# A change to a kernel

A Trainium2 kernel in raw Bass. Each change is traced through the code before it is run; then its result is given, and at the end why.

## The inputs

From the reference program:

~~~python
D_MODEL = 1024
BATCH = 1
SEQ = 1024
DEPTH = 1
DEC_BATCH = 8
DEC_SEQ = 8
PAST_LEN = 1024
PAGE_SIZE = 128
HEAD_DIM = 64
HEADS_PER_GROUP = 4
GROUPS = ((128, 1), (512, 4), (2048, 16))
N_GROUPS = 3
N_ATT_HEADS = N_GROUPS * HEADS_PER_GROUP
ATT_W = N_ATT_HEADS * HEAD_DIM
ATT_OUT_W = HEADS_PER_GROUP * HEAD_DIM
CONV_W = D_MODEL // 2
CONV_K = 3
D_FF = 4 * D_MODEL
N_BUCKETS = 32
MAX_DISTANCE = 2048
BLOCK = 128
EPS = 1e-6
SCALE = HEAD_DIM ** -0.5
SPLITS = (ATT_W, ATT_W, ATT_W, CONV_W, CONV_W, CONV_W, D_MODEL, D_MODEL)
PROJ_W = 3 * ATT_W + 3 * CONV_W + 2 * D_MODEL
kernel_name = "hybrid_dilated_attn_gated_conv_step"
_drawn_inputs = setup_inputs
def setup_inputs(seed: int = 0) -> dict:
    key = jax.random.key(seed)
    ks = jax.random.split(key, 20)
    f32 = jnp.float32
    n = lambda k, shape, s: jax.random.normal(k, shape, f32) * s
    wb = [min(win, PAST_LEN) for win, _ in GROUPS]
    return {
        "x_prompt": n(ks[0], (BATCH, SEQ, D_MODEL), 1.0),
        "x_sample": n(ks[1], (DEC_BATCH, DEC_SEQ, D_MODEL), 1.0),
        "cache_kv_g0": n(ks[2], (DEPTH, DEC_BATCH, wb[0], 2, HEADS_PER_GROUP, HEAD_DIM), 1.0),
        "cache_kv_g1": n(ks[3], (DEPTH, DEC_BATCH, wb[1], 2, HEADS_PER_GROUP, HEAD_DIM), 1.0),
        "cache_kv_g2": n(ks[4], (DEPTH, DEC_BATCH, wb[2], 2, HEADS_PER_GROUP, HEAD_DIM), 1.0),
        "state_conv": n(ks[5], (DEPTH, DEC_BATCH, CONV_K - 1, CONV_W), 1.0),
        "w_in": n(ks[6], (DEPTH, D_MODEL, PROJ_W), D_MODEL ** -0.5),
        "w_att_out": n(ks[7], (DEPTH, ATT_OUT_W, D_MODEL), ATT_OUT_W ** -0.5),
        "w_conv_out": n(ks[8], (DEPTH, CONV_W, D_MODEL), CONV_W ** -0.5),
        "w_o": n(ks[9], (DEPTH, D_MODEL, D_MODEL), D_MODEL ** -0.5),
        "conv_w": n(ks[10], (DEPTH, CONV_K, CONV_W), CONV_K ** -0.5),
        "conv_b": n(ks[11], (DEPTH, CONV_W), 0.02),
        "rel_bias": n(ks[12], (N_BUCKETS, N_ATT_HEADS), 0.5),
        "norm_mix": 1.0 + n(ks[13], (DEPTH, D_MODEL), 0.05),
        "norm_mlp": 1.0 + n(ks[14], (DEPTH, D_MODEL), 0.05),
        "w_ff1": n(ks[15], (DEPTH, D_MODEL, D_FF), D_MODEL ** -0.5),
        "w_ff2": n(ks[16], (DEPTH, D_FF, D_MODEL), D_FF ** -0.5),
        "norm_final": 1.0 + n(ks[17], (D_MODEL,), 0.05),
    }
def setup_inputs(seed=0):
    import zlib
    import numpy as np
    out = dict(_drawn_inputs(seed))
    spreads = {}
    factors = {'conv_b': 5.296}
    for name, (base, spread) in spreads.items():
        noise = np.random.default_rng([zlib.crc32(name.encode()), seed]).standard_normal(out[name].shape)
        drawn = base * np.exp(spread * noise) if base else spread * noise
        out[name] = __import__('jax').numpy.asarray(drawn.astype(out[name].dtype))
    for name, factor in factors.items():
        out[name] = (out[name] * factor).astype(out[name].dtype)
    return out
~~~

## The kernel

This version passes the check below. Parts that the changes do not touch are left out, as marked.

~~~python
from contextlib import ExitStack
import numpy as np
import concourse.bass as bass
from concourse import mybir
F32 = mybir.dt.float32
F32R = mybir.dt.float32r
ACT = mybir.ActivationFunctionType
ALU = mybir.AluOpType
AX_X = mybir.AxisListType.X
ds = bass.ds
P = 128
D = 1024
KD = D // P
SEQ = 1024
NB_S, T_S = 8, 8
SAMP = NB_S * T_S
TOK = SEQ + SAMP
TILES = 9
GROUPS = ((128, 1), (512, 4), (2048, 16))
NG, NH, HD = 3, 4, 64
ATT_W = NG * NH * HD
GW = NH * HD
# ... lines 23 to 27 left out
SCALE = HD ** -0.5
NEG = -1e30
HUGE = 3e38
CH = ((0, 352), (352, 368), (720, 368))
TABLE = 384
WARM = (28, 2)
# ... lines 34 to 40 stand in the diff
    large = exact + (np.log(np.maximum(n, 1) / exact) / np.log(MAX_DISTANCE / exact)
                     * (N_BUCKETS - exact)).astype(np.int32)
    return np.where(n < exact, n, np.minimum(large, N_BUCKETS - 1))
def bias_selector():
    sel = np.zeros((N_BUCKETS + 1, NG, TABLE), np.float32)
    for g, (win, dil) in enumerate(GROUPS):
# ... lines 47 to 55 left out
def key_products(g, half):
# ... lines 57 to 61 left out
    for n in range(lo, hi):
        wide = n + 1 < hi and prev[n + 1]
        out.append((n, n, 2 if wide else 1))
    return out
class Step:
    def __init__(self, c, *terms):
        self.c, self.terms, self.p = c, terms, c % 2
        self.s, self.before = c, c // 2
        for factor, reg in terms:
            self.s = reg * factor + self.s
            self.before = reg * (factor // 2) + self.before
    def __add__(self, n):
        return Step(self.c + n, *self.terms)
def flat(ap):
    return ap.rearrange("p o t -> p (o t)")
def above_zero(value):
    return not isinstance(value, int) or value > 0
def wait_apart(eng, tab_in, *waits):
    values = [v if isinstance(v, int) else eng.compute_val(v) for _, v in waits]
    eng.wait_ge(tab_in, 16 * 6)
    for (sem, _), value in zip(waits, values):
        if above_zero(value):
            eng.wait_ge(sem, value)
def build(nc, x_p, x_s, ckv, state, w_in, w_att, w_conv, w_o, conv_w, conv_b, rel_bias, g_mix,
# ... lines 86 to 88 left out
    at = lambda name, shape, off, dt=F32: nc.alloc_sbuf_tensor_at(name, list(shape), dt, offset=base + off)
    RA, RB, RC, RW, RD = 0, 69632, 139264, 174080, 198656
    xhi = at("xhi", [P, KD, TOK], RA, F32R)
    xlo = at("xlo", [P, KD, TOK], RA + 34816, F32R)
    mhi = at("mhi", [P, KD, TOK], RA, F32R)
    mlo = at("mlo", [P, KD, TOK], RA + 34816, F32R)
# ... lines 95 to 108 left out
    ident = at("ident", [P, P], RD)
    cT = at("cT", [P, FC * 20], RD + 512)
    g2c = at("g2c", [P, KD], RD + 832)
    ssq = at("ssq", [P, 16], RD + 864)
    rst = at("rst", [P, 5, 16], RD + 928)
    st = at("st", [P, 2, 16], RD + 1248)
# ... lines 115 to 125 stand in the diff
    r2b = at("r2b", [P, TOK], RD + 3008)
    xt = at("xt", [P, TILES, D], RB)
    gb = at("gb", [P, D], RB + 36864)
    junk = at("junk", [P, D], RB + 40960)
    stg = [at(f"stg{p}", [P, TOK], RB + 45056 + 4352 * p) for p in range(2)]
    tm = [at(f"tm{p}", [P, TILES, P], RB + 53760 + 4608 * p) for p in range(2)]
# ... lines 132 to 134 left out
    pS = at("pS", [P, 2, 4, 2 * P], RB + 10240)
    vU = at("vU", [P, 8, P], RB + 18432)
    pT = at("pT", [P, 2, 16 * P], RB + 26624)
    oS = at("oS", [P, SEQ], RB + 43008)
    U = at("U", [P, FC, TOK], RB + 47104)
    z = at("z", [P, TOK], RB + 64512)
# ... lines 141 to 152 stand in the diff
    bb = at("bb", [P, TOK], RB + 47104)
    athi = at("athi", [P, 2, TOK], RB + 52224, F32R)
# ... lines 155 to 162 stand in the diff
    acc = at("acc", [P, 368], RD + 7712)
    yT = at("yT", [P, KD, TOK], RB)
    sqf = [at(f"sqf{p}", [P, TOK], RB + 34816 + 4352 * p) for p in range(2)]
    ssf = at("ssf", [P, TOK], RB + 43520)
    yt = [at(f"yt{p}", [P, D], RB + 47872 + 4096 * p) for p in range(3)]
    one = at("one", [P, 1], RD + 2720)
    gfc = at("gfc", [P, KD], RD + 2752)
    bank = [es.enter_context(nc.psum_tensor(f"bank{i}", [P, 512], F32)) for i in range(8)]
    scratch = lambda name, shape: nc.dram_tensor(name, shape, F32, kind="Internal").ap()
    d_T = scratch("d_T", [3, ATT_W, TOK])
    d_tm = scratch("d_tm", [2, NG, TILES, P, GW])
    d_bt = scratch("d_bt", [12, NG, TABLE])
    d_skew = scratch("d_skew", [12, P * TABLE])
# ... lines 176 to 179 left out
    d_m = scratch("d_m", [KD, P, TOK])
    def sem(name):
        return es.enter_context(nc.semaphore(name))
    w_raw = [sem("weights_in0"), sem("weights_in1")]
    w_hi, w_lo, ready = sem("weights_hi"), sem("weights_lo"), sem("chunk_ready")
    taken = [sem(f"chunk{c}_taken") for c in range(3)]
    id_in, tab_in, gb_in, x_in = sem("identity_in"), sem("tables_in"), sem("g_mix_in"), [sem(f"x_in{t}") for t in range(TILES)]
    relb_one, ssq_one, toe_neg, sbias_neg = sem("mask_row_set"), sem("ssq_set"), sem("toeplitz_masked"), sem("sample_bias_masked")
    bt_pe, bt_a, bt_st, const_d = sem("table_multiplied"), sem("table_copied"), sem("table_stored"), sem("constants_copied")
    toe_in, toe_st, sb_in = sem("toeplitz_in"), sem("toeplitz_stored"), sem("sample_bias_in")
# ... lines 190 to 193 left out
    tm_pe, tm_a, tm_d = sem("token_major_turned"), sem("token_major_by_act"), sem("token_major_by_dve")
    tm_st = [sem("token_major_stored0"), sem("token_major_stored1")]
    u_in, uv_in = sem("pair_in"), sem("pair_values_in")
    s_pe, s_d, s_a = sem("scores"), sem("scores_biased"), sem("scores_exp")
    pt_pe, pt_a, pt_d = sem("probs_turned"), sem("probs_by_act"), sem("probs_by_dve")
    pv_pe, o_a, o_d = sem("values"), sem("out_by_act"), sem("out_by_dve")
    o_st = sem("out_stored")
    cs_d, cs_pe, cs_ev, cs_st = sem("state_gathered"), sem("state_turned"), sem("state_copied"), sem("state_stored")
    z_a, z_d, b_hi, b_lo = sem("z_first_term"), sem("z_terms"), sem("b_hi"), sem("b_lo")
# ... lines 203 to 215 stand in the diff
    gf_in, one_p, yT_d, sqf_a, ssf_p = sem("g_final_in"), sem("one_set"), sem("y_weighted"), sem("y_squares"), sem("y_squares_added")
    yn_pe, yn_d, yr_a = sem("y_norms"), sem("y_rstd"), sem("y_root")
    yt_pe, yt_a, yt_d = sem("y_turned"), sem("y_normed_by_act"), sem("y_normed_by_dve")
    y_st = [sem(f"y_stored{i}") for i in range(3)]
    block = es.enter_context(nc.Block())
    view = lambda w: w.rearrange("(k p) c -> p k c", p=P)
    W_IN, W_CONV, W_ATT, W_O, W_1 = (view(w) for w in (w_in, w_conv, w_att, w_o, w_ff1))
# ... lines 223 to 231 left out
    def col(ap, h, n, lo, hi):
        return ap[:, h, lo:hi] if isinstance(h, int) else flat(ap[:, ds(h, 1), lo:hi])
    def stage_chunk(p, g, c):
        t0, n = CH[c]
# ... lines 236 to 248 left out
    def out_copy(g, half):
        dil = GROUPS[g][1]
        src = bank[5][:, :]
# ... lines 252 to 257 left out
    def _(sp):
        def weights(src, nk, st_):
            if above_zero(st_.s - 1):
                sp.wait_ge(w_lo, st_.s - 1)
            sp.dma_start(wr[st_.p][:, 0:nk, :], src).then_inc(w_raw[st_.p], 16)
        for t in range(TILES):
# ... lines 264 to 267 left out
            if t in (2, 5):
                k = t // 5
                weights(W_IN[:, :, k * P:(k + 1) * P], KD, Step(k))
            if t == 0:
# ... lines 272 to 277 stand in the diff
        sp.dma_start(rows[16:19, :], conv_w[0]).then_inc(tab_in, 16)
        sp.dma_start(rows[19:20, :], conv_b).then_inc(tab_in, 16)
        sp.dma_start(grow[:], g_mlp[0].rearrange("(k p) -> k p", p=P)).then_inc(tab_in, 16)
        for k in range(2, 6):
            weights(W_IN[:, :, k * P:(k + 1) * P], KD, Step(k))
# ... lines 283 to 323 left out
        def key_loads(b):
            sp.dma_start(kvc[:, 0, 0:GW], ckv[0][0, ds(b, 1), :, 0].rearrange("b m h e -> (b m) (h e)")).then_inc(k_in, 16)
            sp.dma_start(kvc[:, 1:5, 0:GW], ckv[1][0, ds(b, 1), :, 0].rearrange("b (m r) h e -> (b m) r (h e)", r=4)).then_inc(k_in, 16)
            far = ckv[2][0, ds(b, 1), :, 0].rearrange("b (m r) h e -> (b m) r (h e)", r=16)
            for q in range(2):
                sp.dma_start(kvc[64 * q:64 * q + 64, 5:9, 0:GW], far[:, 4 * q:4 * q + 4, :]).then_inc(k_in, 16)
        def query_loads(b):
            for h in range(NH):
                half = 64 * (h % 2)
                sp.dma_start(qbd[half:half + 64, h // 2::2, h * T_S:(h + 1) * T_S],
# ... lines 334 to 346 stand in the diff
                             d_O.rearrange("(g q h) e t -> q (h e) g t", g=NG, q=2)[hp, :, :, ds(n * P, P)]).then_inc(cm_in, 16)
                for h2 in range(2):
                    sp.dma_start(cC[64 * h2:64 * h2 + 64, hp, :, :],
                                 bass.AP(d_c.tensor, n * P + (2 * hp + h2) * SEQ, [[0, 64], [NH * SEQ, NG], [1, P]])).then_inc(cm_in, 16)
        conv_weights(0)
        gate_b_weights(0)
# ... lines 353 to 359 stand in the diff
        sp.wait_ge(o_st, 32 * 6)
        for k in range(2):
            for g in range(NG):
                stats = lambda h: ((g * NH + h) * 16 + 8 * k) * P
                dil = GROUPS[g][1]
                run = P // dil
                if g == 0:
                    sp.dma_start(cf[:, 3 * k, :], bass.AP(d_st.tensor, stats(0), [[16 * P, NH], [P, 8], [1, P]])).then_inc(cf_in, 16)
# ... lines 368 to 372 left out
        def sequence_loads(b):
# ... lines 374 to 386 left out
            else:
                wait_apart(sp, tab_in, (cm_d, b * 3 - 3))
            combine_loads(b - 1)
        sequence_loads(1)
# ... lines 391 to 428 stand in the diff
        with nc.allow_non_contiguous_dma(reason="one column per 128 features"):
            sp.dma_start(gfc[:], g_fin.rearrange("(k p) -> p k", p=P)).then_inc(gf_in, 16)
        with sp.Fori(0, 4) as q:
            with sp.Fori(0, 4) as i:
                for p in range(2):
                    weights(W_1[:, :, ds(q * D + i * (2 * P) + p * P, P)], KD, Step(S_MLP + p, (16, q), (2, i)))
# ... lines 435 to 448 left out
    def _(pe):
        def chunk(st_, nk, c, hi, lo, tile_wait=None, k0=0, k1=None):
            if k0 == 0:
                if c == 0:
                    pe.wait_ge(w_lo, st_.s + 1)
                if above_zero(st_.s):
                    pe.wait_ge(taken[c], st_.s)
            t0, n = CH[c]
            for k in range(k0, k1 or nk):
                if tile_wait:
                    tile_wait(k)
                a, b = hi[:, k, t0:t0 + n], lo[:, k, t0:t0 + n]
                pe.matmul(bank[c][:, 0:n], wh[st_.p][:, k, :], a, start=(k == 0), stop=False)
                pe.matmul(bank[c][:, 0:n], wh[st_.p][:, k, :], b, start=False, stop=False)
                last = pe.matmul(bank[c][:, 0:n], wl[st_.p][:, k, :], a, start=False, stop=(k == nk - 1))
            if k1 in (None, nk):
                last.then_inc(ready, 1)
        def late(st_, hi, lo, split, ks):
            def tile(k):
                if k == 0:
                    pe.wait_ge(split, ks[0])
                if k in ks:
                    pe.wait_ge(split, k + 1)
            for c in range(3):
                chunk(st_, KD, c, hi, lo, tile if c == 0 else None, 0, ks[0])
            for c in range(3):
                chunk(st_, KD, c, hi, lo, tile if c == 0 else None, ks[0], KD)
# ... lines 476 to 543 left out
        def turn_probs(g, i, j):
            for p in range(2):
# ... lines 546 to 551 left out
                for n in (2 * j, 2 * j + 1):
# ... lines 553 to 555 left out
                    last = pe.transpose(out[:, c0 + P:c0 + 256], pS[:, p, n % 4, P:2 * P], ident[:])
                last.then_inc(pt_pe, 1)
        def values(g, i, half):
# ... lines 559 to 563 left out
            for n, (key, q0, nq) in enumerate(key_products(g, half)):
                c0 = (2 * key + 1) * P + (q0 - key) * P
                for p in range(2):
                    out = slice(HD * p, HD * p + HD)
                    last = pe.matmul(bank[5][out, (q0 - 4 * half) * P:(q0 - 4 * half + nq) * P], vU[:, key, out],
# ... lines 569 to 573 left out
        def pair(g, i, first=False):
            st0, st1 = (Step(S_PROMPT + 4 * g + p, (2, i)) for p in range(2))
# ... lines 576 to 608 left out
        for g in (1, 2):
            if g == 2:
                pe.wait_ge(cs_d, 2)
                pe.wait_ge(s_d, 64)
                for f in range(FC):
                    last = pe.transpose(bank[3][0:18, f * P:(f + 1) * P], csb[:, f, :], ident[:])
                last.then_inc(cs_pe, 1)
                pe.wait_ge(cs_ev, 1)
            with pe.Fori(0, 2) as i:
                pair(g, i)
        KEYS = [[(0, 1 + n) for n in range(4)], [(0, 5 + n) for n in range(4)],
                [(1, 1 + n) for n in range(4)], [(1, 5 + n) for n in range(4)], [(0, 0), (1, 0)]]
# ... lines 621 to 666 stand in the diff
            if isinstance(b, int):
                for c in range(3):
                    chunk(st0, FC, c, bhi, blo)
                for j in range(5):
                    turn_keys(b, j)
            else:
                turn_keys(b, 0)
                turn_keys(b, 1)
                chunk(st0, FC, 0, bhi, blo)
                turn_sample_out(b - 1)
                turn_keys(b, 2)
                turn_keys(b, 3)
                chunk(st0, FC, 1, bhi, blo)
# ... lines 680 to 690 stand in the diff
        pe.wait_ge(o_a, 6)
        sample(0)
        with pe.Fori(1, NB_S) as b:
            sample(b)
# ... lines 695 to 701 stand in the diff
                pe.wait_ge(res_d, i * 6 + 3 * p)
                for t in range(TILES):
                    w = rows_of(t)
                    last = pe.transpose(bank[3 + t // 4][:, (t % 4) * P:(t % 4) * P + w], xp[p][0:w, t, :], ident[0:w, 0:w])
                    if t in (3, 7, 8):
# ... lines 707 to 718 stand in the diff
            for p in range(2):
                for c in range(3):
                    chunk(Step(S_OUT + p, (2, i)), KD, c, mhi, mlo)
# ... lines 722 to 744 left out
        for c, (t0, n) in enumerate(CH):
# ... lines 746 to 753 left out
        for v in range(TILES):
            pe.matmul(bank[6][0:rows_of(v), v:v + 1], ssf[:, v * P:v * P + rows_of(v)], one[:], start=(v == 0), stop=False,
                      skip_group_check=True)
        for c in range(3):
            pe.wait_ge(taken[c], S_END)
        for t in range(TILES):
            w = rows_of(t)
            pe.wait_ge(yT_d, 3 * KD - 3 + sum((t * P + w) > t0 for t0, _ in CH))
            for half in range(2):
# ... lines 763 to 765 left out
                for k in range(4):
                    last = pe.transpose(bank[n % 6][0:w, k * P:(k + 1) * P], yT[:, 4 * half + k, t * P:t * P + w], ident[:])
                last.then_inc(yt_pe, 1)
            if t == 2:
                pe.wait_ge(sqf_a, KD)
                for v in range(TILES):
                    last = pe.matmul(bank[6][0:rows_of(v), v:v + 1], sqf[1][:, v * P:v * P + rows_of(v)], one[:],
# ... lines 773 to 775 left out
    def _(act):
        def split_hi(st_, nk):
            act.wait_ge(w_raw[st_.p], st_.before * 16 + 16)
            if above_zero(st_.s * 3 - 3):
                act.wait_ge(ready, st_.s * 3 - 3)
            act.activation(wh[st_.p][:, 0:nk, :], wr[st_.p][:, 0:nk, :], ACT.Copy).then_inc(w_hi, 1)
        def chunk_in(st_, c):
            act.wait_ge(ready, st_.s * 3 + (c + 1))
# ... lines 784 to 824 left out
            def part(out):
                return out.rearrange("l b n k h e -> (l b n) k (h e)")[:, ds(i, 1), cols].rearrange("n k c -> n (k c)")
# ... lines 827 to 939 left out
        def keys_act(b, j):
            act.wait_ge(kt_pe, b * 6 + (j + 1))
            if j < 4:
                c0 = P + 512 * (j % 2)
# ... lines 944 to 954 left out
        def sample_out(b):
            act.wait_ge(so_pe, b + 1)
            for h in range(NH):
                half, hp = 64 * (h % 2), h // 2
                act.activation(ats[half:half + 64, hp, ds(b * T_S, T_S)],
                               bank[4][half:half + 64, 32 * hp + 8 * h:32 * hp + 8 * h + 8], ACT.Copy).then_inc(ats_a, 1)
        def sample(b):
            st0 = Step(S_SAMPLE, (2, b))
# ... lines 963 to 967 left out
            act.activation(bb[:, 0:352], bank[0][:, 0:352], ACT.Copy).then_inc(taken[0], 1)
            if above_zero(b):
                sample_out(b - 1)
            keys_act(b, 2)
            keys_act(b, 4)
# ... lines 973 to 982 stand in the diff
                chunk_in(st0 + 1, c)
                act.activation(sg[:, t0:t0 + n], bank[c][:, 0:n], ACT.Sigmoid).then_inc(taken[c], 1)
                if c == 0 and above_zero(b):
                    combined_hi(b - 1)
                if c == 2 and not above_zero(b):
                    coefficients_act()
            act.wait_ge(mb_d, b * 3 + 3)
            act.dma_start(d_m[ds(b, 1)].rearrange("o p t -> (o p) t"), bb[:]).then_inc(m_st, 16)
        sample(0)
# ... lines 992 to 999 stand in the diff
                act.wait_ge(ats_a, 32)
                act.activation(athi[:, :, SEQ:TOK], ats[:], ACT.Copy).then_inc(at_hi, 1)
            if p == 1:
                act.wait_ge(m_st, 16 * NB_S)
                act.wait_ge(at_lo, 9)
            for c, (t0, n) in enumerate(CH):
                chunk_in(st_, c)
# ... lines 1007 to 1026 stand in the diff
                split_hi(st_ + 1, KD)
                for c in range(3):
                    act.wait_ge(taken[c], st_.s + 1)
                act.activation(col(hhi, j, KD, 0, TOK), col(x2, j, KD, 0, TOK), ACT.Copy, scale=g2c[:, ds(j, 1)]).then_inc(h_hi, 1)
                wait_apart(act, tab_in, (sqa_p, j))
                act.activation(sq2[:], col(x2, j, KD, 0, TOK), ACT.Square).then_inc(sq_a, 1)
# ... lines 1033 to 1078 left out
        for t in range(TILES):
# ... lines 1080 to 1083 left out
            act.activation(yt[t % 3][0:w, 0:512], bank[(2 * t) % 6][0:w, :], ACT.Copy,
                           scale=rst[0:w, 4, t:t + 1]).then_inc(yt_a, 1)
    @block.vector
    def _(dve):
        f32 = lambda ap: ap.bitcast(F32)
        def split_lo(st_, nk):
            dve.wait_ge(w_hi, st_.s + 1)
            dve.tensor_tensor(wl[st_.p][:, 0:nk, :], wr[st_.p][:, 0:nk, :], f32(wh[st_.p][:, 0:nk, :]),
                              ALU.subtract).then_inc(w_lo, 1)
        def chunk_in(st_, c):
            dve.wait_ge(ready, st_.s * 3 + (c + 1))
# ... lines 1095 to 1294 left out
        def gated(b, st_, c):
            t0, n = CH[c]
            dve.wait_ge(taken[c], st_.s + 1)
            dve.tensor_tensor(bb[:, t0:t0 + n], bb[:, t0:t0 + n], sg[:, t0:t0 + n], ALU.mult).then_inc(mb_d, 1)
        def sample(b):
            st0 = Step(S_SAMPLE, (2, b))
            split_lo(st0 + 1, KD)
            keys_dve(b, 1)
            keys_dve(b, 3)
            if above_zero(b):
# ... lines 1305 to 1350 stand in the diff
                dve.tensor_tensor(atlo[:, :, SEQ:TOK], ats[:], f32(athi[:, :, SEQ:TOK]), ALU.subtract).then_inc(at_lo, 1)
            for k in range(3):
# ... lines 1353 to 1382 stand in the diff
                j, st_ = i * 2 + p, Step(S_OUT + p, (2, i))
                split_lo(st_ + 1, KD)
                for c, (t0, n) in enumerate(CH):
                    chunk_in(st_, c)
                    x = col(x2, j, KD, t0, t0 + n)
                    dve.tensor_tensor(x, bank[c][:, 0:n], x, ALU.add).then_inc(taken[c], 1)
# ... lines 1389 to 1461 left out
    def _(pool):
# ... lines 1463 to 1471 left out
        for g in range(NG):
            for h in range(NH):
                pool.dma_start(d_skew[g * NH + h].rearrange("(p c) -> p c", c=TABLE),
                             bass.AP(d_bt.tensor, table(g, h), [[0, P], [1, TABLE]])).then_inc(toe_st, 16)
        pool.wait_ge(toe_st, 16 * 12)
        pool.wait_ge(toe_neg, 1)
        for h in range(NH):
            for r in range(2):
                pool.dma_start(toe2[64 * r:64 * r + 64, h, 64 * r:64 * r + 64],
                             bass.AP(d_skew.tensor, (2 * NH + h) * P * TABLE + DIAG0, [[TABLE - 1, 64], [1, 64]])).then_inc(toe_in, 16)
        pool.wait_ge(toe_in, 16 * 8)
# ... lines 1483 to 1513 stand in the diff
        pool.wait_ge(ones_p, 2)
        with pool.Fori(0, KD) as j:
            pool.wait_ge(sq_a, j + 1)
            pool.tensor_tensor(ssqa[:], ssqa[:], sq2[:], ALU.add).then_inc(sqa_p, 1)
# ... lines 1518 to 1550 left out
~~~

## The check

Each version is built for the chip and then run in the instruction-level simulator with its race detector on. The run must end, and the outputs must be finite and agree with the reference within bounds. A version can fail by a data race, a semaphore race, a deadlock, NaN or inf, wrong values, a read of memory that it has not written, or a refusal by the build. The simulator fills memory that was never written with NaN and refuses most reads of bytes that still belong to an earlier tile. The race detector takes semaphore waits and drains, with what follows from them, as order. Queue order serves between TensorE's matmuls and transposes, except in the row-tile case below; on another engine it does not order a compute instruction's write after an earlier compute instruction's read, whatever the distance. It also counts as data races, when nothing orders them, two engines on one PSUM bank and 32-partition quadrant, reads included; two matmuls from different row tiles of one tiling mode into one bank and quadrant; and two Pool instructions in which different Q7 cores both read or both write the same 16 partitions, the cores being counted from each operand's start partition. A wait on an engine's compute instruction covers its earlier compute instructions. Most reads of SBUF or PSUM bytes last written under another tensor's name are refused, padding included.

## Change 1, to the kernel above

~~~diff
--- before.py
+++ after.py
@@ -34,7 +34,7 @@
 DIAG0 = 255
 COL_Q, COL_B, COL_C, COL_H, COL_GA, COL_GB = 0, 2304, 2816, 3328, 3840, 4864
 PROJ_W = 5888
-S_QKV, S_PROMPT, S_SAMPLE, S_GATE, S_MIX, S_OUT, S_MLP, S_END = 0, 18, 30, 46, 54, 62, 70, 134
+S_QKV, S_PROMPT, S_SAMPLE, S_GATE, S_OUT, S_MLP, S_END = 0, 18, 30, 46, 62, 70, 134
 def bucket(dist):
     n = np.asarray(dist)
     exact = N_BUCKETS // 2
@@ -115,11 +115,14 @@
     stT = at("stT", [32, P], RD + 1376)
     us = at("us", [P, NB_S, T_S + 2], RD + 2400)
     csb = at("csb", [P, FC, 18], RD + 2720)
-    bias_s = at("bias_s", [32, 1176], RD + 3008)
+    bias_s = at("bias_s", [P, 296], RD + 3008)
+    fold = at("fold", [P, 32], RD + 4192)
+    al = at("al", [P, 1], RD + 4320)
+    sr = at("sr", [1, 6, P], RD + 4352)
     cst = at("cst", [18, CONV_W], RD + 7712)
     cO = at("cO", [P, 2, NG, P], RD + 7712)
     cC = at("cC", [P, 2, NG, P], RD + 10784)
-    sm = at("sm", [32, 16], RD + 13856)
+    sm = at("sm", [P, 2], RD + 13856)
     ones = at("ones", [P, P], RD + 7712)
     ssqa = at("ssqa", [P, TOK], RD + 8224)
     sq2 = at("sq2", [P, TOK], RD + 3008)
@@ -141,12 +144,12 @@
     kvc = at("kvc", [P, TILES, 2 * GW], RB)
     kTs = at("kTs", [P, 2, TILES * P], RB + 18432)
     cf = at("cf", [32, 18, P], RB + 52224)
-    xs = at("xs", [32, 1176], RB + 27648)
-    pTs = at("pTs", [P, 320], RB + 32384)
-    qbd = at("qbd", [P, 6, 32], RB + 33664)
-    kst = at("kst", [P, 6, T_S], RB + 34432)
-    vn = at("vn", [NG * T_S, GW], RB + 34624)
-    osn = at("osn", [32, GW], RB + 35648)
+    xs = at("xs", [P, 3 * P], RB + 27648)
+    pTs = at("pTs", [P, 3, P], RB + 29184)
+    vx = at("vx", [P, 4, GW], RB + 30720)
+    qbd = at("qbd", [P, 6, 32], RB + 34816)
+    kst = at("kst", [P, 6, T_S], RB + 35584)
+    osn = at("osn", [P, GW], RB + 35776)
     sg = at("sg", [P, TOK], RB + 36864)
     ats = at("ats", [P, 2, SAMP], RB + 41216)
     cS = at("cS", [P, 2, P], RB + 41728)
@@ -155,8 +158,7 @@
     atlo = at("atlo", [P, 2, TOK], RB + 60928, F32R)
     xp = [at(f"xp{p}", [P, TILES, P], RB + 8192 + 4608 * p) for p in range(2)]
     sga = at("sga", [P, KD, TOK], RB + 17408)
-    ml = [at(f"ml{j}", [P, TOK], RB + 4352 * j if j < 2 else RA + 34816 + 4352 * j) for j in range(KD)]
-    mt = [at(f"mt{p}", [P, TOK], RB + 8704 + 4352 * p) for p in range(2)]
+    ml = [at(f"ml{p}", [P, TOK], off) for p, off in enumerate((RB, RD + 3008))]
     hhi = at("hhi", [P, KD, TOK], RB, F32R)
     hlo = at("hlo", [P, KD, TOK], RB + 34816, F32R)
     rel = [at(f"rel{i}", [P, 368], RD + off) for i, off in enumerate((1248, 12576))]
@@ -203,13 +205,15 @@
     cf_in, cf_d, cf_a, cf_st = sem("stats_in"), sem("coef_by_dve"), sem("coef_exp"), sem("coef_stored")
     q_zero, k_in, q_in, v_in = sem("q_zeroed"), sem("sample_keys_in"), sem("sample_queries_in"), sem("sample_values_in")
     kt_pe, kt_a, kt_d = sem("keys_turned"), sem("keys_by_act"), sem("keys_by_dve")
-    xq_pe, xq_d, xq_a, rl_d = sem("sample_scores"), sem("sample_biased"), sem("sample_exp"), sem("sample_sums")
+    xq_pe, xq_d, xq_a = sem("sample_scores"), sem("sample_biased"), sem("sample_exp")
+    fold_in, nr_pe, nr_d, nr_a = sem("fold_in"), sem("sample_max_row"), sem("sample_max_differences"), sem("sample_group_exp")
+    sr_pe, al_d, al_pe, al_c = sem("sample_sum_row"), sem("sample_weights"), sem("sample_weights_turned"), sem("sample_weights_copied")
     sv_pe, sn_d, so_pe, ats_a = sem("sample_values"), sem("sample_normed"), sem("sample_out_turned"), sem("sample_out")
     mb_d, m_st = sem("gated_convolution"), sem("gates_stored")
     cm_in, cm_d, at_hi, at_lo = sem("combine_in"), sem("combined"), sem("att_hi"), sem("att_lo")
-    res_in, mix_in = [sem("residual_in0"), sem("residual_in1")], [sem(f"mix_in{j}") for j in range(KD)]
+    res_in, mix_in = [sem("residual_in0"), sem("residual_in1")], [sem("mix_in0"), sem("mix_in1")]
     res_pe, res_d = sem("residual_turned"), sem("residual_copied")
-    mt_p, m_hi, m_lo = sem("mixed"), sem("m_hi"), sem("m_lo")
+    m_d, m_hi, m_lo = sem("mixed"), sem("m_hi"), sem("m_lo")
     sq_a, sqa_p, h_hi, h_lo = sem("x2_squares"), sem("squares_added"), sem("h_hi"), sem("h_lo")
     ones_p, n2_pe, r2_d = sem("ones_set"), sem("norm2_sum"), sem("norm2")
     f_rel, f_hi, f_lo, y_d = sem("relu"), sem("f_hi"), sem("f_lo"), sem("mlp_added")
@@ -272,6 +276,8 @@
                 sp.dma_start(ident[:], identity).then_inc(id_in, 16)
             if t == 1:
                 sp.dma_start(gb[:], bass.AP(g_mix.tensor, 0, [[0, P], [1, D]])).then_inc(gb_in, 16)
+        for c in range(4):
+            sp.dma_start(fold[32 * c:32 * c + 32, :], identity[0:32, 0:32]).then_inc(fold_in, 16)
         sp.dma_start(onehot[:], selector).then_inc(tab_in, 16)
         sp.dma_start(relb[0:N_BUCKETS, :], rel_bias).then_inc(tab_in, 16)
         sp.dma_start(rows[0:16, :], state.rearrange("l b k c -> (l b k) c")).then_inc(tab_in, 16)
@@ -334,13 +340,13 @@
                              d_T[0].rearrange("(g h e) t -> h e g t", g=NG, h=NH)[h, :, :, ds(b * T_S + SEQ, T_S)]).then_inc(q_in, 16)
             sp.dma_start(kst[:], d_T[1].rearrange("(j p) t -> p j t", p=P)[:, :, ds(b * T_S + SEQ, T_S)]).then_inc(q_in, 16)
         def value_loads(b):
-            sp.dma_start(kvc[:, 0, GW:2 * GW], ckv[0][0, ds(b, 1), :, 1].rearrange("b m h e -> (b m) (h e)")).then_inc(v_in, 16)
+            sp.dma_start(vx[0:32, :, :], ckv[0][0, ds(b, 1), :, 1].rearrange("b (c r) h e -> (b r) c (h e)", r=32)).then_inc(v_in, 16)
             sp.dma_start(kvc[:, 1:5, GW:2 * GW], ckv[1][0, ds(b, 1), :, 1].rearrange("b (m r) h e -> (b m) r (h e)", r=4)).then_inc(v_in, 16)
             far = ckv[2][0, ds(b, 1), :, 1].rearrange("b (m r) h e -> (b m) r (h e)", r=16)
             for q in range(2):
                 sp.dma_start(kvc[64 * q:64 * q + 64, 5:9, GW:2 * GW], far[:, 4 * q:4 * q + 4, :]).then_inc(v_in, 16)
             for g in range(NG):
-                sp.dma_start(vn[g * T_S:(g + 1) * T_S, :], d_tm[1, g, 8, ds(b * T_S, T_S), :]).then_inc(v_in, 16)
+                sp.dma_start(vx[32:32 + T_S, g, :], d_tm[1, g, 8, ds(b * T_S, T_S), :]).then_inc(v_in, 16)
         def combine_loads(n):
             for hp in range(2):
                 sp.dma_start(cO[:, hp, :, :],
@@ -353,7 +359,7 @@
         sp.wait_ge(s_d, 96)
         sp.wait_ge(pt_pe, 53)
         key_loads(0)
-        sp.wait_ge(q_zero, 1)
+        sp.wait_ge(q_zero, 3)
         query_loads(0)
         value_loads(0)
         sp.wait_ge(z_d, 24)
@@ -391,38 +397,38 @@
         with sp.Fori(2, NB_S) as b:
             sequence_loads(b)
         def gate_a_weights(i, p):
-            weights(W_IN[:, :, ds(i * (2 * P) + (COL_GA + p * P), P)], KD, Step(S_GATE + p, (2, i)))
+            weights(W_IN[:, :, ds(i * (2 * P) + (COL_GA + p * P), P)], KD, Step(S_GATE + 2 * p, (4, i)))
         def residual_loads(i, p):
             if above_zero(i * 6 + 3 * (p - 1)):
                 sp.wait_ge(res_pe, i * 6 + 3 * (p - 1))
             j = i * 2 + p
             sp.dma_start(xp[p][:, 0:8, :], x_p[0].rearrange("(t p) d -> p t d", p=P)[:, :, ds(j * P, P)]).then_inc(res_in[p], 16)
             sp.dma_start(xp[p][0:SAMP, 8, :], xs_dram[:, ds(j * P, P)]).then_inc(res_in[p], 16)
-        def mix_weights(j):
-            weights(W_ATT[:, :, j * P:(j + 1) * P], 2, Step(S_MIX + j))
-        def mix_loads(j):
-            sp.dma_start(ml[j][:], d_m[j]).then_inc(mix_in[j], 16)
+        def mix_weights(i, p):
+            weights(W_ATT[:, :, ds(i * (2 * P) + p * P, P)], 2, Step(S_GATE + 2 * p + 1, (4, i)))
+        def mix_loads(i, p):
+            if i * 2 + p >= 2:
+                sp.wait_ge(m_d, i * 2 + p - 1)
+            sp.dma_start(ml[p][:], d_m[i * 2 + p]).then_inc(mix_in[p], 16)
         gate_a_weights(0, 0)
         sp.wait_ge(cm_d, 21)
         combine_loads(NB_S - 1)
-        gate_a_weights(0, 1)
+        mix_weights(0, 0)
         sp.wait_ge(sv_pe, NB_S)
         for p in range(2):
             residual_loads(0, p)
         sp.wait_ge(m_st, 16 * NB_S)
-        mix_loads(0)
-        with sp.Fori(1, 4) as i:
+        mix_loads(0, 0)
+        gate_a_weights(0, 1)
+        mix_weights(0, 1)
+        sp.wait_ge(so_pe, NB_S)
+        mix_loads(0, 1)
+        for i in range(1, 4):
             for p in range(2):
                 gate_a_weights(i, p)
                 residual_loads(i, p)
-        mix_weights(0)
-        sp.wait_ge(res_pe, 21)
-        mix_loads(1)
-        mix_weights(1)
-        sp.wait_ge(ready, 3 * S_MIX)
-        for j in range(2, KD):
-            mix_loads(j)
-            mix_weights(j)
+                mix_weights(i, p)
+                mix_loads(i, p)
         with sp.Fori(0, 4) as i:
             for p in range(2):
                 weights(W_O[:, :, ds(i * (2 * P) + p * P, P)], KD, Step(S_OUT + p, (2, i)))
@@ -621,46 +627,55 @@
         def turn_keys(b, j):
             if j == 0:
                 pe.wait_ge(k_in, b * 64 + 64)
-            pe.wait_ge(kt_a if j % 2 == 0 else kt_d, b * (3 if j % 2 == 0 else 4) + j // 2)
+            pe.wait_ge(kt_a if j % 2 == 0 else kt_d, b * 3 + j // 2)
             for n, (hp, tile) in enumerate(KEYS[j]):
                 last = pe.transpose(bank[6 + j % 2][:, n * P:(n + 1) * P], kvc[:, tile, hp * P:(hp + 1) * P], ident[:])
             last.then_inc(kt_pe, 1)
         def sample_scores(b):
             pe.wait_ge(q_in, b * 80 + 80)
             pe.wait_ge(kt_a, b * 3 + 3)
-            pe.wait_ge(kt_d, b * 4 + 2)
+            pe.wait_ge(kt_d, b * 3 + 2)
+            pe.wait_ge(al_c, b)
+            for hp in range(2):
+                for c in range(4):
+                    pe.matmul(bank[3][32 * c:32 * c + 32, 0:256], qbd[:, (2 if c < 2 else 4) + hp, :],
+                              kTs[:, hp, P + 256 * c:P + 256 * c + 256], start=(hp == 0), stop=(hp == 1), skip_group_check=True)
+                for c in range(4):
+                    pe.matmul(bank[3][32 * c:32 * c + 32, 256:288], qbd[:, hp, :], kTs[:, hp, 32 * c:32 * c + 32],
+                              start=False, stop=(hp == 1), skip_group_check=True)
+                for c in range(4):
+                    own = 2 * min(c, 2) + hp
+                    last = pe.matmul(bank[3][32 * c:32 * c + 32, 288:296], qbd[:, own, :], kst[:, own, :],
+                                     start=False, stop=(hp == 1), skip_group_check=True)
+            last.then_inc(xq_pe, 1)
+        def turn_maxima(b):
+            wait_apart(pe, tab_in, (xq_d, b + 1))
+            pe.transpose(bank[3][0:1, 0:P], sm[:, 0:1], ident[:]).then_inc(nr_pe, 1)
+        def turn_sample_probs(b):
+            wait_apart(pe, tab_in, (kt_d, b * 3 + 2))
+            pe.wait_ge(xq_a, b + 1)
+            for n in range(3):
+                last = pe.transpose(bank[7][:, P * n:P * n + P], xs[:, P * n:P * n + P], ident[:])
+            last.then_inc(kt_pe, 1)
+            pe.wait_ge(nr_d, b * 2 + 2)
+            pe.transpose(bank[3][0:1, P:2 * P], sm[:, 1:2], ident[:]).then_inc(sr_pe, 1)
+        def sample_values(b):
+            wait_apart(pe, tab_in, (al_d, b * 4 + 4))
+            pe.transpose(bank[3][:, 256:257], sr[:, 5, :], ident[0:1, 0:1]).then_inc(al_pe, 1)
+            pe.wait_ge(v_in, b * 112 + 112)
+            pe.wait_ge(kt_d, b * 3 + 3)
             pe.wait_ge(sn_d, b)
-            pe.wait_ge(ats_a, b * 4)
-            for hp in range(2):
-                pe.matmul(bank[3][0:32, 0:P], qbd[:, hp, :], kTs[:, hp, 0:P], start=(hp == 0), stop=(hp == 1),
-                          skip_group_check=True)
-            for g in range(NG):
-                for hp in range(2):
-                    pe.matmul(bank[3][0:32, P + 8 * g:P + 8 * g + 8], qbd[:, 2 * g + hp, :], kst[:, 2 * g + hp, :],
-                              start=False, stop=(hp == 1), skip_group_check=True)
-            for g in (1, 2):
-                for hp in range(2):
-                    last = pe.matmul(bank[3 + g][0:32, :], qbd[:, 2 * g + hp, :], kTs[:, hp, P + 512 * (g - 1):P + 512 * g],
-                                     start=(hp == 0), stop=(hp == 1))
-            last.then_inc(xq_pe, 1)
-        def turn_sample_probs(b):
-            wait_apart(pe, tab_in, (kt_d, b * 4 + 2))
-            pe.wait_ge(xq_a, b * 3 + 3)
-            for n, c0 in enumerate([0] + [152 + P * m for m in range(8)]):
-                pe.transpose(bank[7][:, 32 * n:32 * n + 32], xs[:, c0:c0 + P], ident[0:32, 0:32])
-            pe.transpose(bank[7][0:24, 288:320], xs[:, P:P + 24], ident[0:32, 0:32]).then_inc(kt_pe, 1)
-        def sample_values(b):
-            pe.wait_ge(v_in, b * 112 + 112)
-            wait_apart(pe, tab_in, (kt_d, b * 4 + 4))
-            pe.matmul(bank[3][0:32, 0:GW], pTs[0:24, 288:320], vn[:], start=True, stop=False)
-            for n in range(TILES):
-                last = pe.matmul(bank[3][0:32, 0:GW], pTs[:, 32 * n:32 * n + 32], kvc[:, n, GW:2 * GW],
-                                 start=False, stop=(n == TILES - 1))
+            for n in range(3):
+                for c in range(4):
+                    values = vx[:, c, :] if n == 2 else kvc[:, 1 + 2 * c + n, GW:2 * GW]
+                    last = pe.matmul(bank[5][32 * c:32 * c + 32, 0:GW], pTs[:, n, 32 * c:32 * c + 32], values,
+                                     start=(n == 0), stop=(n == 2), skip_group_check=True)
             last.then_inc(sv_pe, 1)
         def turn_sample_out(b):
             wait_apart(pe, tab_in, (sn_d, b + 1))
+            pe.wait_ge(ats_a, b * 4)
             for hp in range(2):
-                last = pe.transpose(bank[4][:, 32 * hp:32 * hp + 32], osn[:, hp * P:(hp + 1) * P], ident[0:32, 0:32])
+                last = pe.matmul(bank[4][:, 32 * hp:32 * hp + 32], osn[:, hp * P:(hp + 1) * P], fold[:], start=True, stop=True)
             last.then_inc(so_pe, 1)
         def sample(b):
             st0 = Step(S_SAMPLE, (2, b))
@@ -680,11 +695,15 @@
                 turn_keys(b, 4)
                 chunk(st0, FC, 2, bhi, blo)
             sample_scores(b)
-            chunk(st0 + 1, KD, 0, xhi, xlo)
+            chunk(st0 + 1, KD, 0, xhi, xlo, k1=4)
+            turn_maxima(b)
+            chunk(st0 + 1, KD, 0, xhi, xlo, k0=4)
             chunk(st0 + 1, KD, 1, xhi, xlo)
             turn_sample_probs(b)
             chunk(st0 + 1, KD, 2, xhi, xlo)
             sample_values(b)
+        pe.wait_ge(q_zero, 3)
+        pe.wait_ge(fold_in, 64)
         pe.wait_ge(b_lo, 12)
         pe.wait_ge(pt_a, 30)
         pe.wait_ge(pt_d, 24)
@@ -695,7 +714,7 @@
         turn_sample_out(NB_S - 1)
         with pe.Fori(0, 4) as i:
             for p in range(2):
-                st_ = Step(S_GATE + p, (2, i))
+                st_ = Step(S_GATE + 2 * p, (4, i))
                 chunk(st_, KD, 0, xhi, xlo)
                 pe.wait_ge(ats_a, 32)
                 pe.wait_ge(res_in[p], i * 32 + 32)
@@ -707,12 +726,13 @@
                         last.then_inc(res_pe, 1)
                 chunk(st_, KD, 1, xhi, xlo)
                 chunk(st_, KD, 2, xhi, xlo)
-        pe.wait_ge(at_lo, 9)
-        with pe.Fori(0, 4) as i:
-            for p in range(2):
+                pe.wait_ge(at_lo, 9)
                 for c in range(3):
-                    chunk(Step(S_MIX + p, (2, i)), 2, c, athi, atlo)
-        late(Step(S_OUT), mhi, mlo, m_lo, (KD - 3, KD - 2, KD - 1))
+                    chunk(st_ + 1, 2, c, athi, atlo)
+        for k in range(KD):
+            pe.wait_ge(m_lo, k + 1)
+            for c in range(3):
+                chunk(Step(S_OUT), KD, c, mhi, mlo, None, k, k + 1)
         for c in range(3):
             chunk(Step(S_OUT + 1), KD, c, mhi, mlo)
         with pe.Fori(1, 4) as i:
@@ -973,10 +993,11 @@
             chunk_in(st0, 2)
             act.activation(bb[:, 720:TOK], bank[2][:, 0:368], ACT.Copy).then_inc(taken[2], 1)
             split_hi(st0 + 2, KD)
-            act.wait_ge(xq_d, b * 4 + 4)
-            for k, (c0, w) in enumerate(((0, 152), (152, 512), (664, 512))):
-                act.activation(xs[:, c0:c0 + w], xs[:, c0:c0 + w], ACT.Exp, bias=sm[:, 3:4], scale=-1.0,
-                               accum_out=sm[:, 4 + k:5 + k]).then_inc(xq_a, 1)
+            act.wait_ge(xq_d, b + 1)
+            act.activation(xs[:, 0:296], xs[:, 0:296], ACT.Exp, bias=sm[:, 0:1], scale=-1.0,
+                           accum_out=sm[:, 1:2]).then_inc(xq_a, 1)
+            wait_apart(act, tab_in, (nr_d, b * 2 + 2))
+            act.activation(sr[:, 2, :], sr[:, 1, :], ACT.Exp, scale=-1.0).then_inc(nr_a, 1)
             if above_zero(b):
                 act.wait_ge(mb_d, b * 3)
             for c, (t0, n) in enumerate(CH):
@@ -992,8 +1013,8 @@
         with act.Fori(1, NB_S) as b:
             sample(b)
         def gate_act(i, p):
-            j, st_ = i * 2 + p, Step(S_GATE + p, (2, i))
-            split_hi(st_ + 1, KD)
+            j, st_ = i * 2 + p, Step(S_GATE + 2 * p, (4, i))
+            split_hi(st_ + 1, 2)
             if isinstance(i, int) and p == 0:
                 sample_out(NB_S - 1)
                 combined_hi(NB_S - 1)
@@ -1007,20 +1028,15 @@
                 act.activation(col(sga, j, KD, t0, t0 + n), bank[c][:, 0:n], ACT.Sigmoid).then_inc(taken[c], 1)
         for p in range(2):
             gate_act(0, p)
+            split_hi(Step(S_GATE + 2 * p + 2), KD)
         with act.Fori(1, 4) as i:
             for p in range(2):
                 gate_act(i, p)
-        def m_split_hi(j, p):
-            act.wait_ge(mt_p, j + 1)
-            act.activation(col(mhi, j, KD, 0, TOK), mt[p][:], ACT.Copy).then_inc(m_hi, 1)
-        split_hi(Step(S_MIX + 1), 2)
-        with act.Fori(0, 3) as i:
-            for p in range(2):
-                split_hi(Step(S_MIX + 2 + p, (2, i)), 2)
-                m_split_hi(i * 2 + p, p)
-        split_hi(Step(S_OUT), KD)
-        for j in (6, 7):
-            m_split_hi(j, j % 2)
+                split_hi(Step(S_GATE + 2 * p + 2, (4, i)), KD)
+        act.wait_ge(ready, 3 * (S_OUT - 1))
+        for j in range(KD):
+            act.wait_ge(m_d, j + 1)
+            act.activation(mhi[:, j, :], sga[:, j, :], ACT.Copy).then_inc(m_hi, 1)
         with act.Fori(0, 4) as i:
             for p in range(2):
                 j, st_ = i * 2 + p, Step(S_OUT + p, (2, i))
@@ -1305,46 +1321,58 @@
                 dve.wait_ge(m_st, b * 16)
             chunk_in(st0, 1)
             dve.tensor_copy(bb[:, 352:720], bank[1][:, 0:368]).then_inc(taken[1], 1)
-            wait_apart(dve, tab_in, (xq_pe, b + 1), (kt_pe, b * 6))
-            for k, (c0, w, src) in enumerate(((0, 152, 3), (152, 512, 4), (664, 512, 5))):
-                dve.tensor_tensor_reduce(xs[:, c0:c0 + w], bank[src][0:32, 0:w], bias_s[:, c0:c0 + w],
-                                         -SCALE, HUGE, ALU.add, ALU.min, sm[:, k:k + 1]).then_inc(xq_d, 1)
-            dve.wait_ge(xq_d, b * 4 + 3)
-            dve.tensor_reduce(sm[:, 3:4], sm[:, 0:3], AX_X, ALU.min).then_inc(xq_d, 1)
+            wait_apart(dve, tab_in, (xq_pe, b + 1), (kt_pe, b * 6), (sr_pe, b))
+            dve.tensor_tensor_reduce(xs[:, 0:296], bank[3][:, 0:296], bias_s[:], -SCALE, HUGE, ALU.add, ALU.min,
+                                     sm[:, 0:1]).then_inc(xq_d, 1)
+            groups = lambda row: row.rearrange("p (c k) -> p c k", c=4)
+            over = lambda row: row.rearrange("p (c k) -> p k c", c=4)
+            wide = lambda row: row[:, None, :].broadcast_to([1, 4, 32])
+            dve.wait_ge(nr_pe, b + 1)
+            dve.tensor_reduce(sr[:, 0, 0:32], over(bank[3][0:1, 0:P]), AX_X, ALU.min).then_inc(nr_d, 1)
+            wait_apart(dve, tab_in, (nr_d, b * 2 + 1), (nr_a, b))
+            dve.tensor_tensor(groups(sr[:, 1, :]), groups(bank[3][0:1, 0:P]), wide(sr[:, 0, 0:32]),
+                              ALU.subtract).then_inc(nr_d, 1)
             split_lo(st0 + 2, KD)
             if above_zero(b):
                 combined(b - 1)
             gated(b, st0 + 1, 0)
-            dve.wait_ge(xq_a, b * 3 + 3)
-            dve.tensor_reduce(sm[:, 7:8], sm[:, 4:7], AX_X, ALU.add).then_inc(rl_d, 1)
-            dve.wait_ge(rl_d, b * 2 + 1)
-            dve.reciprocal(sm[:, 8:9], sm[:, 7:8]).then_inc(rl_d, 1)
             if above_zero(b):
                 combined_lo(b - 1)
             gated(b, st0 + 1, 1)
             if above_zero(b):
                 dve.wait_ge(sv_pe, b)
             dve.wait_ge(kt_pe, b * 6 + 6)
-            dve.tensor_copy(pTs[:, 0:288], bank[7][:, 0:288]).then_inc(kt_d, 1)
-            dve.tensor_copy(pTs[0:24, 288:320], bank[7][0:24, 288:320]).then_inc(kt_d, 1)
+            dve.tensor_copy(pTs[:].rearrange("p n c -> p (n c)"), bank[7][:, 0:3 * P]).then_inc(kt_d, 1)
+            dve.wait_ge(nr_a, b + 1)
+            dve.wait_ge(sr_pe, b + 1)
+            dve.tensor_tensor(sr[:, 3, :], sr[:, 2, :], bank[3][0:1, P:2 * P], ALU.mult).then_inc(al_d, 1)
+            wait_apart(dve, tab_in, (al_d, b * 4 + 1))
+            dve.tensor_reduce(sr[:, 4, 0:32], over(sr[:, 3, :]), AX_X, ALU.add).then_inc(al_d, 1)
+            wait_apart(dve, tab_in, (al_d, b * 4 + 2))
+            dve.reciprocal(sr[:, 4, 32:64], sr[:, 4, 0:32]).then_inc(al_d, 1)
+            wait_apart(dve, tab_in, (al_d, b * 4 + 3), (al_pe, b))
+            dve.tensor_tensor(groups(sr[:, 5, :]), groups(sr[:, 2, :]), wide(sr[:, 4, 32:64]), ALU.mult).then_inc(al_d, 1)
             gated(b, st0 + 1, 2)
             if not above_zero(b):
                 coefficient_exponents()
             dve.wait_ge(sv_pe, b + 1)
             if above_zero(b):
                 dve.wait_ge(so_pe, b)
-            dve.wait_ge(rl_d, b * 2 + 2)
-            dve.tensor_scalar(osn[:], bank[3][0:32, 0:GW], sm[:, 8:9], None, ALU.mult).then_inc(sn_d, 1)
+            dve.wait_ge(al_pe, b + 1)
+            dve.tensor_copy(al[:], bank[3][:, 256:257]).then_inc(al_c, 1)
+            wait_apart(dve, tab_in, (al_c, b + 1))
+            dve.tensor_scalar(osn[:], bank[5][:, 0:GW], al[:], None, ALU.mult).then_inc(sn_d, 1)
             if not above_zero(b):
                 coefficients()
-        dve.wait_ge(sb_in, 16 * 33)
+        dve.wait_ge(sb_in, 16 * 37)
         sample(0)
         with dve.Fori(1, NB_S) as b:
             sample(b)
         def gate_dve(i, p):
             j = i * 2 + p
-            split_lo(Step(S_GATE + 1 + p, (2, i)), KD)
-            if isinstance(i, int) and p == 0:
+            st_ = Step(S_GATE + 2 * p, (4, i))
+            split_lo(st_ + 1, 2)
+            if isinstance(i, int) and i + p == 0:
                 combined(NB_S - 1)
                 combined_lo(NB_S - 1)
                 dve.wait_ge(at_hi, 9)
@@ -1353,30 +1381,44 @@
                 dve.wait_ge(res_pe, j * 3 + (k + 1))
                 n = 512 if k < 2 else SAMP
                 dve.tensor_copy(col(x2, j, KD, 512 * k, 512 * k + n), bank[3 + k][:, 0:n]).then_inc(res_d, 1)
+            split_lo(st_ + 2, KD)
+        def mixed(i, p):
+            st_, j = Step(S_GATE + 2 * p + 1, (4, i)), i * 2 + p
+            for c, (t0, n) in enumerate(CH):
+                chunk_in(st_, c)
+                dve.wait_ge(taken[c], st_.s)
+                g = col(sga, j, KD, t0, t0 + n)
+                dve.tensor_tensor(g, bank[c][:, 0:n], g, ALU.mult).then_inc(taken[c], 1)
+        def add_convolution(i, p):
+            st_, j = Step(S_GATE + 2 * p + 1, (4, i)), i * 2 + p
+            for c in range(3):
+                dve.wait_ge(taken[c], st_.s + 1)
+            dve.wait_ge(mix_in[p], i * 16 + 16)
+            g = col(sga, j, KD, 0, TOK)
+            dve.tensor_tensor(g, g, ml[p][:], ALU.add).then_inc(m_d, 1)
+        def m_split_lo(j):
+            dve.wait_ge(m_hi, j + 1)
+            dve.tensor_tensor(mlo[:, j, :], sga[:, j, :], f32(mhi[:, j, :]), ALU.subtract).then_inc(m_lo, 1)
         for p in range(2):
             gate_dve(0, p)
-        with dve.Fori(1, 4) as i:
+            mixed(0, p)
+            add_convolution(0, p)
+        with dve.Fori(1, 3) as i:
             for p in range(2):
                 gate_dve(i, p)
-        def mixed(st_, nk_next, j, p):
-            split_lo(st_ + 1, nk_next)
-            if above_zero(j - 1):
-                dve.wait_ge(m_lo, j - 1)
-            for c, (t0, n) in enumerate(CH):
-                chunk_in(st_, c)
-                dve.tensor_tensor(mt[p][:, t0:t0 + n], bank[c][:, 0:n], col(sga, j, KD, t0, t0 + n), ALU.mult).then_inc(taken[c], 1)
-        def m_split_lo(j, p):
-            dve.wait_ge(m_hi, j + 1)
-            dve.tensor_tensor(col(mlo, j, KD, 0, TOK), mt[p][:], f32(col(mhi, j, KD, 0, TOK)), ALU.subtract).then_inc(m_lo, 1)
-        mixed(Step(S_MIX), 2, 0, 0)
-        with dve.Fori(0, 3) as i:
-            mixed(Step(S_MIX + 1, (2, i)), 2, i * 2 + 1, 1)
-            m_split_lo(i * 2, 0)
-            mixed(Step(S_MIX + 2, (2, i)), 2, i * 2 + 2, 0)
-            m_split_lo(i * 2 + 1, 1)
-        mixed(Step(S_MIX + 7), KD, 7, 1)
-        for j in (6, 7):
-            m_split_lo(j, j % 2)
+                mixed(i, p)
+                add_convolution(i, p)
+        gate_dve(3, 0)
+        mixed(3, 0)
+        add_convolution(3, 0)
+        gate_dve(3, 1)
+        m_split_lo(0)
+        mixed(3, 1)
+        for j in range(1, 5):
+            m_split_lo(j)
+        add_convolution(3, 1)
+        for j in range(5, KD):
+            m_split_lo(j)
         dve.wait_ge(res_d, 24)
         with dve.Fori(0, 4) as i:
             for p in range(2):
@@ -1483,31 +1525,30 @@
         pool.dma_start(d_toe2.rearrange("h p c -> p h c"), toe2[:]).then_inc(toe_st, 16)
         pool.wait_ge(sbias_neg, 1)
         rowh = NG * TABLE
-        pool.dma_start(bias_s[:, 0:136], bass.AP(d_skew.tensor, P - 1, [[P * TABLE, NH], [TABLE - 1, T_S], [1, 136]])).then_inc(sb_in, 16)
+        near = lambda at_, n: bass.AP(d_skew.tensor, P - 1 + at_, [[P * TABLE, NH], [TABLE - 1, T_S], [1, n]])
+        for c in range(4):
+            pool.dma_start(bias_s[32 * c:32 * c + 32, 256:288], near(32 * c, 32)).then_inc(sb_in, 16)
+        pool.dma_start(bias_s[0:32, 288:296], near(P, T_S)).then_inc(sb_in, 16)
         with nc.allow_non_contiguous_dma(reason="a few single biases"):
             for t in range(T_S):
                 r, q = t % 4, t // 4
-                part = bias_s[t:32:T_S, :]
-                pool.dma_start(part[:, 152 + P * r:152 + P * r + P],
+                part = lambda c: bias_s[32 * c + t:32 * c + 32:T_S, :]
+                half = P * (r % 2)
+                pool.dma_start(part(r // 2)[:, half:half + P],
                              bass.AP(d_bt.tensor, table(1, 0) + 127 - q, [[rowh, NH], [1, P]])).then_inc(sb_in, 16)
-                pool.dma_start(part[:, 136 + r:144:4],
+                pool.dma_start(part(1)[:, 288 + r:296:4],
                              bass.AP(d_bt.tensor, table(1, 0) + DIAG0 - q, [[rowh, NH], [1, 2]])).then_inc(sb_in, 16)
-                pool.dma_start(part[:, 664 + P * r + 64 * q:664 + P * r + 64 * q + 64],
+                pool.dma_start(part(2 + r // 2)[:, half + 64 * q:half + 64 * q + 64],
                              bass.AP(d_bt.tensor, table(2, 0) + 191, [[rowh, NH], [1, 64]])).then_inc(sb_in, 16)
-                pool.dma_start(part[:, 144 + t:145 + t],
+                pool.dma_start(part(2)[:, 288 + t:289 + t],
                              bass.AP(d_bt.tensor, table(2, 0) + DIAG0, [[rowh, NH], [1, 1]])).then_inc(sb_in, 16)
         pool.wait_ge(pv_pe, 12)
         pool.wait_ge(sbias_neg, 1)
         pool.memset(qbd[:], 0.0).then_inc(q_zero, 1)
-        pool.wait_ge(q_zero, 1)
-        for j in range(KD):
-            for c in range(3):
-                pool.wait_ge(taken[c], S_MIX + 1 + j)
-            pool.wait_ge(mix_in[j], 16)
-            pool.tensor_tensor(mt[j % 2][:], mt[j % 2][:], ml[j][:], ALU.add).then_inc(mt_p, 1)
-            pool.wait_ge(mt_p, j + 1)
+        pool.memset(vx[:], 0.0).then_inc(q_zero, 1)
+        pool.memset(xs[:, 296:3 * P], 0.0).then_inc(q_zero, 1)
+        pool.wait_ge(q_zero, 3)
         pool.wait_ge(at_lo, 9)
-        pool.wait_ge(q_zero, 1)
         pool.memset(ones[:], 1.0).then_inc(ones_p, 1)
         pool.wait_ge(ones_p, 1)
         pool.memset(ssqa[:], 0.0).then_inc(ones_p, 1)
~~~

### Trace

1. The diff, hunk by hunk.
- S_MIX goes; gate and mix steps now alternate from 46 to 61.
- `bias_s` becomes [P,296]; `fold`, `al`, `sr` are new; `sm` becomes [P,2].
- `xs`, `pTs`, `vx`, `qbd`, `kst`, `osn` move; `vn` and `mt` go; `ml` becomes two buffers.
- New semaphores: `fold_in`, `nr_*`, `sr_pe`, `al_*`, `m_d`; `mix_in` has two.
- SP: `fold` loads, `vx` loads, `q_zero` 3, interleaved gate and mix loads.
- PE: scores in four quadrants of bank 3, maxima, sum and weight turns, values in bank 5, a folding matmul into bank 4, mix inside the gate loop, step 62 by k.
- ACT: one exp, group exp, new split order, `mhi` copies from `sga`.
- DVE: group merge, mixing in place, late `m_split_lo`.
- Pool: bias DMAs, three memsets, no mixing.

2. Bytes in RD. `bias_s` 3008+1184=4192; `fold` to 4320; `al` to 4324; `sr` 4352+3072=7424, below 7712. `ml[1]` covers 3008..7360, over all of these. Its first load follows `sp.wait_ge(so_pe, NB_S)`. That matmul waits `sn_d` 8, which follows every `bias_s`, `sr` and `al` use, and it reads `fold` itself. The overlap is ordered. Early tiles among the left-out declarations cannot be judged.

3. Bytes in RB. `kTs` ends at 27648; `xs` to 29184; `pTs` to 30720; `vx` 4096 to 34816; `qbd` 768 to 35584; `kst` 192 to 35776; `osn` 1024 to 36800, before `sg` at 36864. `xs`, `pTs`, `vx`, `qbd`, `kst` and `osn` lie in `pT`, and the memsets follow `pv_pe` 12 (3 groups, 2 pairs, 2 halves).

4. Is all read data written? `xs[:, 256:384]` is turned: 256:296 come from DVE, 296:384 from the memset, and PE waits `q_zero` 3. `vx` rows 40:128 and `vx[32:40,3]` keep the zeros; SP waits `q_zero` 3 before loading. v_in per trip is 1+1+2+3=7 DMAs, 112. sb_in is 4+1+8*4=37, matching the wait.

5. Does the mapping agree? For c=0, `kTs` columns P..P+255 are tiles 1,2, bias goes to `part(r // 2)` at half r%2, and values use tile `1 + 2*c + n`. c=3 gives tiles 7,8, bias `part(2 + r//2)`. Near keys 32c+r sit in `vx[r,c]` and bias columns 256:288. New keys use own=0,2,4,4; quadrant 3 has no bias written at 288:296, so it depends on the mask fill on the left-out line that signals `sbias_neg`. Every quadrant row has valid near keys (c=0, t=7 still has keys above 7).

6. Merge by hand. `sm0` is minus the row maximum; the group minimum N is minus the overall maximum; `sr1=sm0-N`; exp with scale -1 gives exp(max_c-M). Sums are scaled, added over c, inverted and multiplied back. `fold` is four stacked 32x32 identities, so the matmul adds the four weighted parts into the same [feature, 8h+t] layout ACT reads. Correct.

7. Do bank 3 start flags clear another sum? The PSUM page of the Trainium skill states that a start clears the bank only in the quadrants written. Each quadrant gets start once, at hp=0 on columns 0:256; columns 256:296 then find clear bits and overwrite, and hp=1 adds. Bank 5 likewise starts once per quadrant. All use K=128, so only column tiles differ.

8. PSUM overlap of engines. DVE reads bank 3 scores, signals `xq_d`; PE turns maxima after it. DVE reads the row twice, `nr_d` 2b+2; PE turns sums after that. DVE multiplies, `al_d` 4b+4; PE turns weights after it. `al_c` b gates the next scores. Bank 5 waits `sn_d` b, bank 4 waits `ats_a` 4b, with sample_out(b-1) giving four increments each. Bank 7 waits `kt_d` 3b+2.

9. Write after read on small rows. `sm` and `xs` are rewritten after `sr_pe` b and `kt_pe` 6b; PE had waited `xq_a` b, so ACT's read is covered. `sr1` waits `nr_a` b. `sr0` follows `nr_pe` b+1, whose PE instruction waited `xq_d` b+1, covering earlier DVE work. `sr5` waits `al_pe` b. `al` follows `al_pe` b+1, which lies behind the previous `sn_d`. Each read after write on DVE has its own wait.

10. Counts. kt_d is 2 key copies plus 1 per trip: waits 3b, 3b+1, 3b+2, 3b+3. kt_pe stays 6. nr_d is 2, al_d 4. Trip b=7 ends at kt_d 24, sn_d 8. For a cycle: turn_maxima sits after four k products of step st0+1, and DVE needs only scores and earlier turns; ACT's `split_hi(st0+2)` needs step st0. No cycle.

11. Gate and mix order. SP issues 46,47,48,49, then 50..61, then 62. ACT splits 47, 48, 49, 50 and so on to 62; DVE the same. `split_hi(48)` waits ready 141, all of step 46, already read by its sigmoid. SP's 49 waits w_lo 48, given by `split_lo(47)`; 50 waits 49, `split_lo(48)`. Middle trip i=2, p=0: gate is 54, weights wait w_lo 53, given by `split_lo(52)` ending gate_dve(1,0). The last, 62, waits w_lo 61, given by `split_lo(60)`. No cycle appears.

12. taken[c] has two incrementers. ACT raises it to 47, PE waits 47 for step 47, DVE waits 47 and raises it to 48, PE waits 48 before step 48. Each increment is behind the previous through `ready`, so no ambiguous wait. `sga` is read by DVE after the sigmoid's increment.

13. `ml` reuse: load j waits `m_d` j-1, the read of j-2. mix_in[p] waits 16i+16 with one DMA in flight. `ml[0]` and `xp` over `kvc` follow `sv_pe` 8. `sga[2]` over `xs` and `sga[6]` over `bb` come after ACT's `at_lo` 9 and `m_st` waits at p==1.

14. Does `mhi` overwrite `xhi` in use? ACT waits ready 3*61=183, step 60 complete, the last reader. `mlo` follows `m_hi`. DVE calls m_split_lo(0) with m_d already 7, so m_hi 1 arrives; j=7 waits m_d 8 from add_convolution(3,1). PE step 62 waits m_lo k+1, w_lo 63 and taken 62, all reachable. Later `hhi` and `sq2` writes wait taken 63, behind all m_lo and `ml` reads.

15. Pool's `ones` and `ssqa` lie over `cO` and `cC`; `at_lo` 9 comes after DVE's last combine.

16. Forecast: no fault found. The riskiest new access is the `ml[1]` load over `sr`, `bias_s` and `fold`, closed by `sp.wait_ge(so_pe, NB_S)`. Residual doubt lies in the left-out mask fill and in builder acceptance of the broadcast rows.

Verdict before the run: it passes the check (chance of passing: 80 in 100).

### Result

The version passed the check. It also gave the right result on a Trainium2 chip.

## Why change 1 passed

A near version failed with a data race:

~~~text
RaceCondition: Single-core race (core 0)
WRITE(ml1_126) without proper synchronization with prior op READ(fold_80) which is PE instruction #4100, but this WRITE is only synchronized with PE instructions through #4098. The current op is SDMA packets on HWDGE queue of SP (qSPDynamicHW) engines 0,1,2,3,4,5,6,7,8,9,10,11,12,13,14,15 (#297 on engine 0).
Prior Instruction I-3633 :  PE Matmult out=[dt.float32@bank4_set+32:[[512, 128], [1, 32]]] in=[dt.float32@fold_80_set:[[32, 128], [1, 32]], dt.float32@osn_115_set+128:[[256, 128], [1, 128]]] start_tensor_calc=True stop_tensor_calc=True tile_size=(128, 128) tile_position=(0, 0)  update:S[sample_out_turned]++1
[cut]
~~~

From that version to this one:

~~~diff
--- before.py
+++ after.py
@@ -422,4 +422,5 @@
         gate_a_weights(0, 1)
         mix_weights(0, 1)
+        sp.wait_ge(so_pe, NB_S)
         mix_loads(0, 1)
         for i in range(1, 4):
~~~

The riskiest place is the second mix buffer. `ml` now has two tiles, and `ml[1]` starts at `RD + 3008` with 4352 bytes, up to 7360. That range covers `bias_s` (3008 to 4192), `fold` (4192 to 4320), `al` and most of `sr` (4352 to 7424). The last reader of `fold` is `turn_sample_out(NB_S - 1)`, whose matmul is `osn[:, hp * P:(hp + 1) * P], fold[:]`.

The near version lacks only `sp.wait_ge(so_pe, NB_S)` before `mix_loads(0, 1)`. SP there had already waited for `sv_pe` 8, but the folding matmuls follow `sample_values(7)`. The message names the pair: the DMA write of `ml1` against the PE matmul that reads `fold` and writes `bank4` at +32, the `hp` = 1 one. It was PE #4100, and the write was ordered only through #4098, which is likely the last values matmul.

With the line, `so_pe` 8 comes from that `hp` = 1 matmul itself. That matmul waited for `sn_d` 8, so the last uses of `bias_s`, `al` and `sr` are behind it too.

The rule comes from the checker's description and the message: a DMA write over bytes that PE still reads needs a semaphore wait. Elsewhere the mix steps are ordered by `taken`, `m_d` and `ready`, and the run passed.

The trace in hindsight. Step 2 decided it: it named the overlap of `ml[1]` with `fold` and closed it with `sp.wait_ge(so_pe, NB_S)`, the line whose absence made the near version race. Step 16 ranked the same access first.

Step 1 is false on two of the buffers that it says "move": `vx` is a new name that takes over from `vn` and the near-group values, and `xs` keeps its offset `RB + 27648` and changes only its shape. The byte sums, DMA counts and step numbers in the other steps hold on recount.

Step 5 rested on the left-out mask fill for columns 288:296 of quadrant 3, and step 2 left earlier tiles open. The pass settles both as far as the check goes, and settles the builder's acceptance of the broadcast rows. The right result on the chip comes from its own run.

To carry over. To carry over: when a DMA-loaded buffer is placed over constants that another engine reads, find the last reader of every covered tile and check that what the issuing queue has waited for proves that reader finished, for example a semaphore of that reader, of a later compute instruction of the reader's engine, or of an instruction that had itself waited for one of these; a wait on the stage just before it, as `sv_pe` was here, is too early.
